# Re-spacing the late modulation tiles (early set, merge and output phases) and the release of the attention-output bank in the first block

A Trainium2 kernel in raw Bass, reviewed for correctness before it was run.

## The reference

~~~python
import jax, jax.numpy as jnp
from jax import lax
import numpy as np
import math
D_MODEL = 2048
BATCH = 1
SEQ = 256
DEPTH = 1
GMLP_WIDTH = 1024
GMLP_GROUPS = 8
GMLP_GROUP_DIM = GMLP_WIDTH // GMLP_GROUPS
CHUNK = 128
ATTN_HEADS = 8
HEAD_DIM = 128
ATTN_WIDTH = ATTN_HEADS * HEAD_DIM
Q_LORA_RANK = 512
IDX_HEADS = 16
IDX_HEAD_DIM = 64
IDX_ROPE_DIM = 32
INDEX_TOPK = 256
QUERY_BLOCK = 128
ROPE_THETA = 10000.0
FFN_HIDDEN = -(-8 * D_MODEL // (3 * 256)) * 256
N_MOD = 6
NORM_EPS = 1e-6
COL_UV = 0
COL_QLAT = COL_UV + 2 * GMLP_WIDTH
COL_K = COL_QLAT + Q_LORA_RANK
COL_V = COL_K + ATTN_WIDTH
COL_KIDX = COL_V + ATTN_WIDTH
COL_IDXW = COL_KIDX + IDX_HEAD_DIM
COL_GATE = COL_IDXW + IDX_HEADS
IN_COLS = COL_GATE + 2 * D_MODEL
def rms_norm(x, g):
    xf = x.astype(jnp.float32)
    y = xf * lax.rsqrt(jnp.mean(xf * xf, axis=-1, keepdims=True) + NORM_EPS)
    return (y * g.astype(jnp.float32)).astype(x.dtype)
def layer_norm(x, g, b):
    xf = x.astype(jnp.float32)
    mu = jnp.mean(xf, axis=-1, keepdims=True)
    xc = xf - mu
    var = jnp.mean(xc * xc, axis=-1, keepdims=True)
    return (xc * lax.rsqrt(var + NORM_EPS) * g.astype(jnp.float32) + b.astype(jnp.float32)).astype(x.dtype)
def rope_tables(seq, dim):
    inv = 1.0 / (ROPE_THETA ** (jnp.arange(0, dim, 2, dtype=jnp.float32) / dim))
    ang = jnp.arange(seq, dtype=jnp.float32)[:, None] * inv[None, :]
    return jnp.cos(ang), jnp.sin(ang)
def apply_rope(x, cos, sin):
    xf = x.astype(jnp.float32)
    half = xf.shape[-1] // 2
    x1, x2 = xf[..., :half], xf[..., half:]
    c = cos[None, :, None, :]
    s = sin[None, :, None, :]
    return jnp.concatenate([x1 * c - x2 * s, x2 * c + x1 * s], axis=-1).astype(x.dtype)
def apply_partial_rope(x, cos, sin):
    return jnp.concatenate([apply_rope(x[..., :IDX_ROPE_DIM], cos, sin), x[..., IDX_ROPE_DIM:]], axis=-1)
def gmlp_spatial_gating(uv, ln_g, ln_b, w_s, b_s):
    B, S, _ = uv.shape
    z = jax.nn.gelu(uv)
    u, v = z[..., :GMLP_WIDTH], z[..., GMLP_WIDTH:]
    v = layer_norm(v, ln_g, ln_b)
    v = v.reshape(B, S // CHUNK, CHUNK, GMLP_GROUPS, GMLP_GROUP_DIM)
    causal = jnp.tril(jnp.ones((CHUNK, CHUNK), dtype=bool))
    w = jnp.where(causal[None], w_s, 0).astype(v.dtype)
    sv = jnp.einsum('gts,bcsgd->bctgd', w, v) + b_s.T.astype(v.dtype)[None, None, :, :, None]
    return u * sv.reshape(B, S, GMLP_WIDTH)
def dsa_attention(q, k, v, q_idx, k_idx, idx_w):
    B, S, H, Dh = q.shape
    topk = min(INDEX_TOPK, S // 4)
    n_blocks = S // QUERY_BLOCK
    key_pos = jnp.arange(S)
    scale = HEAD_DIM ** -0.5
    gather = jax.vmap(lambda kk, ii: kk[ii])
    def one_block(i):
        t0 = i * QUERY_BLOCK
        qb = lax.dynamic_slice_in_dim(q, t0, QUERY_BLOCK, axis=1)
        qib = lax.dynamic_slice_in_dim(q_idx, t0, QUERY_BLOCK, axis=1)
        wb = lax.dynamic_slice_in_dim(idx_w, t0, QUERY_BLOCK, axis=1)
        q_pos = t0 + jnp.arange(QUERY_BLOCK)
        causal = key_pos[None, :] <= q_pos[:, None]
        logits = jnp.einsum('bqhd,bsd->bqhs', qib, k_idx).astype(jnp.float32)
        score = jnp.einsum('bqhs,bqh->bqs', jax.nn.relu(logits), wb.astype(jnp.float32))
        score = jnp.where(causal[None], score, -jnp.inf)
        _, sel = lax.top_k(score, topk)
        valid = sel <= q_pos[None, :, None]
        k_sel = gather(k, sel)
        v_sel = gather(v, sel)
        att = jnp.einsum('bqhd,bqkhd->bhqk', qb, k_sel).astype(jnp.float32) * scale
        att = jnp.where(valid[:, None], att, -jnp.inf)
        p = jax.nn.softmax(att, axis=-1).astype(v.dtype)
        return jnp.einsum('bhqk,bqkhd->bqhd', p, v_sel)
    out = lax.map(one_block, jnp.arange(n_blocks))
    return out.transpose(1, 0, 2, 3, 4).reshape(B, S, H * Dh)
def first_inputs(seed: int = 0) -> dict:
    key = jax.random.key(seed)
    ks = iter(jax.random.split(key, 32))
    f32 = jnp.float32
    def nrm(shape, scale):
        return jax.random.normal(next(ks), shape, f32) * scale
    def gain(shape):
        return 1.0 + 0.1 * jax.random.normal(next(ks), shape, f32)
    L = DEPTH
    return {
        "x": nrm((BATCH, SEQ, D_MODEL), 1.0),
        "c": nrm((BATCH, D_MODEL), 1.0),
        "w_mod": nrm((L, D_MODEL, N_MOD * D_MODEL), 0.5 * D_MODEL ** -0.5),
        "b_mod": nrm((L, N_MOD * D_MODEL), 0.01),
        "g_pre_mix": gain((L, D_MODEL)),
        "g_post_mix": gain((L, D_MODEL)),
        "w_in": nrm((L, D_MODEL, IN_COLS), D_MODEL ** -0.5),
        "gmlp_ln_g": gain((L, GMLP_WIDTH)),
        "gmlp_ln_b": nrm((L, GMLP_WIDTH), 0.02),
        "gmlp_w_s": nrm((L, GMLP_GROUPS, CHUNK, CHUNK), CHUNK ** -0.5),
        "gmlp_b_s": gain((L, GMLP_GROUPS, CHUNK)),
        "q_lat_norm_g": gain((L, Q_LORA_RANK)),
        "w_q_up": nrm((L, Q_LORA_RANK, ATTN_WIDTH), Q_LORA_RANK ** -0.5),
        "w_qidx_up": nrm((L, Q_LORA_RANK, IDX_HEADS * IDX_HEAD_DIM), Q_LORA_RANK ** -0.5),
        "kidx_ln_g": gain((L, IDX_HEAD_DIM)),
        "kidx_ln_b": nrm((L, IDX_HEAD_DIM), 0.02),
        "w_proj_a": nrm((L, GMLP_WIDTH, D_MODEL), GMLP_WIDTH ** -0.5),
        "w_proj_b": nrm((L, ATTN_WIDTH, D_MODEL), ATTN_WIDTH ** -0.5),
        "w_out": nrm((L, D_MODEL, D_MODEL), D_MODEL ** -0.5),
        "g_pre_ffn": gain((L, D_MODEL)),
        "g_post_ffn": gain((L, D_MODEL)),
        "w_ffn_gate": nrm((L, D_MODEL, FFN_HIDDEN), D_MODEL ** -0.5),
        "w_ffn_up": nrm((L, D_MODEL, FFN_HIDDEN), D_MODEL ** -0.5),
        "w_ffn_down": nrm((L, FFN_HIDDEN, D_MODEL), FFN_HIDDEN ** -0.5),
    }
def first_block(x, c, w_mod, b_mod, g_pre_mix, g_post_mix, w_in, gmlp_ln_g, gmlp_ln_b, gmlp_w_s, gmlp_b_s,
              q_lat_norm_g, w_q_up, w_qidx_up, kidx_ln_g, kidx_ln_b, w_proj_a, w_proj_b, w_out,
              g_pre_ffn, g_post_ffn, w_ffn_gate, w_ffn_up, w_ffn_down):
    B, S, D = x.shape
    cos_a, sin_a = rope_tables(S, HEAD_DIM)
    cos_i, sin_i = rope_tables(S, IDX_ROPE_DIM)
    idx_w_scale = (IDX_HEADS ** -0.5) * (IDX_HEAD_DIM ** -0.5)
    for l in range(DEPTH):
        mod = (c @ w_mod[l] + b_mod[l]).reshape(B, N_MOD, D)
        shift_m, scale_m, gate_m = mod[:, 0, None], mod[:, 1, None], mod[:, 2, None]
        shift_f, scale_f, gate_f = mod[:, 3, None], mod[:, 4, None], mod[:, 5, None]
        h = rms_norm(x, g_pre_mix[l]) * (1 + scale_m) + shift_m
        proj = h @ w_in[l]
        y_a = gmlp_spatial_gating(proj[..., COL_UV:COL_QLAT], gmlp_ln_g[l], gmlp_ln_b[l],
                                  gmlp_w_s[l], gmlp_b_s[l])
        q_lat = rms_norm(proj[..., COL_QLAT:COL_K], q_lat_norm_g[l])
        q = apply_rope((q_lat @ w_q_up[l]).reshape(B, S, ATTN_HEADS, HEAD_DIM), cos_a, sin_a)
        k = apply_rope(proj[..., COL_K:COL_V].reshape(B, S, ATTN_HEADS, HEAD_DIM), cos_a, sin_a)
        v = proj[..., COL_V:COL_KIDX].reshape(B, S, ATTN_HEADS, HEAD_DIM)
        q_idx = apply_partial_rope((q_lat @ w_qidx_up[l]).reshape(B, S, IDX_HEADS, IDX_HEAD_DIM), cos_i, sin_i)
        k_idx = layer_norm(proj[..., COL_KIDX:COL_IDXW], kidx_ln_g[l], kidx_ln_b[l])
        k_idx = apply_partial_rope(k_idx[:, :, None, :], cos_i, sin_i)[:, :, 0, :]
        idx_w = proj[..., COL_IDXW:COL_GATE] * idx_w_scale
        y_b = dsa_attention(q, k, v, q_idx, k_idx, idx_w)
        gates = jax.nn.sigmoid(proj[..., COL_GATE:])
        merged = gates[..., :D] * (y_a @ w_proj_a[l]) + gates[..., D:] * (y_b @ w_proj_b[l])
        mix_out = merged @ w_out[l]
        x = x + gate_m * rms_norm(mix_out, g_post_mix[l])
        h2 = rms_norm(x, g_pre_ffn[l]) * (1 + scale_f) + shift_f
        f = (jax.nn.silu(h2 @ w_ffn_gate[l]) * (h2 @ w_ffn_up[l])) @ w_ffn_down[l]
        x = x + gate_f * rms_norm(f, g_post_ffn[l])
    return x
DEPTH_2 = 2
N_A_LAYERS = DEPTH_2 // 2
N_B_LAYERS = DEPTH_2 - N_A_LAYERS
RMS_EPS = 1e-6
E_A = D_MODEL
POOL_WINDOWS = (2, 4, 8, 16)
N_POOL_GROUPS = len(POOL_WINDOWS)
POOL_GROUP_DIM = E_A // N_POOL_GROUPS
HEADS_PER_GROUP = D_MODEL // HEAD_DIM
DILATED_PAIRS = ((128, 1), (512, 4), (2048, 16))
N_DIL_GROUPS = len(DILATED_PAIRS)
E_B = HEADS_PER_GROUP * HEAD_DIM
NEG_INF = -1e30
def rmsnorm(x, g):
    xf = x.astype(jnp.float32)
    inv = lax.rsqrt(jnp.mean(xf * xf, axis=-1, keepdims=True) + RMS_EPS)
    return (xf * inv).astype(x.dtype) * g
def rope_tables_2(seq):
    inv_freq = 1.0 / (ROPE_THETA ** (jnp.arange(0, HEAD_DIM, 2, dtype=jnp.float32) / HEAD_DIM))
    ang = jnp.arange(seq, dtype=jnp.float32)[:, None] * inv_freq[None, :]
    return jnp.cos(ang), jnp.sin(ang)
def apply_rope_2(t, cos, sin):
    tf = t.astype(jnp.float32)
    t1, t2 = tf[..., : HEAD_DIM // 2], tf[..., HEAD_DIM // 2:]
    c, s = cos[None, :, None, :], sin[None, :, None, :]
    return jnp.concatenate([t1 * c - t2 * s, t2 * c + t1 * s], axis=-1).astype(t.dtype)
def multiscale_causal_pool(u):
    b, s, _ = u.shape
    u4 = u.reshape(b, s, N_POOL_GROUPS, POOL_GROUP_DIM)
    csum = jnp.cumsum(u4.astype(jnp.float32), axis=1)
    csum = jnp.concatenate([jnp.zeros_like(csum[:, :1]), csum], axis=1)
    win = jnp.asarray(POOL_WINDOWS, dtype=jnp.int32)
    t1 = jnp.arange(1, s + 1, dtype=jnp.int32)[:, None]
    lower = jnp.maximum(t1 - win[None, :], 0)
    c_lo = csum[:, lower, jnp.arange(N_POOL_GROUPS)[None, :], :]
    count = jnp.minimum(t1, win[None, :]).astype(jnp.float32)
    mean = (csum[:, 1:] - c_lo) / count[None, :, :, None]
    return (mean - u4.astype(jnp.float32)).astype(u.dtype)
def dilated_window_attention(q, k, v, window, dilation):
    b, s, h, hd = q.shape
    d = dilation
    nb = window // dilation
    m = s // d
    nblk = -(-m // nb)
    m_pad = nblk * nb
    def residues(t):
        return t.reshape(b, m, d, h, hd).transpose(0, 2, 3, 1, 4)
    qr, kr, vr = residues(q), residues(k), residues(v)
    qb = jnp.pad(qr, ((0, 0), (0, 0), (0, 0), (0, m_pad - m), (0, 0))).reshape(b, d, h, nblk, nb, hd)
    kv_pad = ((0, 0), (0, 0), (0, 0), (nb, m_pad - m), (0, 0))
    kp = jnp.pad(kr, kv_pad).reshape(b, d, h, nblk + 1, nb, hd)
    vp = jnp.pad(vr, kv_pad).reshape(b, d, h, nblk + 1, nb, hd)
    kb = jnp.concatenate([kp[:, :, :, :-1], kp[:, :, :, 1:]], axis=4)
    vb = jnp.concatenate([vp[:, :, :, :-1], vp[:, :, :, 1:]], axis=4)
    scores = jnp.einsum('bdhnqc,bdhnkc->bdhnqk', qb, kb).astype(jnp.float32) * (1.0 / math.sqrt(hd))
    r_idx = jnp.arange(nb)[:, None]
    c_idx = jnp.arange(2 * nb)[None, :]
    band = (c_idx >= r_idx) & (c_idx <= r_idx + nb)
    blk = jnp.arange(nblk)[:, None, None]
    mask = band[None] & (blk * nb + c_idx[None] >= nb)
    scores = jnp.where(mask[None, None, None], scores, NEG_INF)
    lse = jax.nn.logsumexp(scores, axis=-1)
    p = jnp.exp(scores - lse[..., None]).astype(v.dtype)
    out = jnp.einsum('bdhnqk,bdhnkc->bdhnqc', p, vb)
    out = out.reshape(b, d, h, m_pad, hd)[:, :, :, :m]
    lse = lse.reshape(b, d, h, m_pad)[:, :, :, :m]
    out = out.transpose(0, 3, 1, 2, 4).reshape(b, s, h, hd)
    lse = lse.transpose(0, 3, 1, 2).reshape(b, s, h)
    return out, lse
def second_inputs(seed: int = 0) -> dict:
    key = jax.random.key(seed)
    ks = jax.random.split(key, 13)
    f32 = jnp.float32
    x = jax.random.normal(ks[0], (BATCH, SEQ, D_MODEL), f32)
    norm_a = 1.0 + 0.1 * jax.random.normal(ks[1], (N_A_LAYERS, D_MODEL), f32)
    w_in_a = jax.random.normal(ks[2], (N_A_LAYERS, D_MODEL, 2 * E_A), f32) * D_MODEL ** -0.5
    w_grp_a = jax.random.normal(ks[3], (N_A_LAYERS, N_POOL_GROUPS, POOL_GROUP_DIM, POOL_GROUP_DIM), f32) * POOL_GROUP_DIM ** -0.5
    scale_a = 1.0 + 0.1 * jax.random.normal(ks[4], (N_A_LAYERS, E_A), f32)
    w_out_a = jax.random.normal(ks[5], (N_A_LAYERS, E_A, D_MODEL), f32) * E_A ** -0.5
    norm_kv = 1.0 + 0.1 * jax.random.normal(ks[6], (D_MODEL,), f32)
    w_k = jax.random.normal(ks[7], (D_MODEL, E_B), f32) * D_MODEL ** -0.5
    w_v = jax.random.normal(ks[8], (D_MODEL, E_B), f32) * D_MODEL ** -0.5
    norm_b = 1.0 + 0.1 * jax.random.normal(ks[9], (N_B_LAYERS, D_MODEL), f32)
    w_in_b = jax.random.normal(ks[10], (N_B_LAYERS, D_MODEL, N_DIL_GROUPS * E_B + E_B), f32) * D_MODEL ** -0.5
    w_out_b = jax.random.normal(ks[11], (N_B_LAYERS, E_B, D_MODEL), f32) * E_B ** -0.5
    norm_f = 1.0 + 0.1 * jax.random.normal(ks[12], (D_MODEL,), f32)
    return {"x": x, "norm_a": norm_a, "w_in_a": w_in_a, "w_grp_a": w_grp_a, "scale_a": scale_a,
            "w_out_a": w_out_a, "norm_kv": norm_kv, "w_k": w_k, "w_v": w_v, "norm_b": norm_b,
            "w_in_b": w_in_b, "w_out_b": w_out_b, "norm_f": norm_f}
def second_block(x, norm_a, w_in_a, w_grp_a, scale_a, w_out_a, norm_kv, w_k, w_v, norm_b, w_in_b, w_out_b, norm_f):
    b, s, _ = x.shape
    cos, sin = rope_tables_2(s)
    k_shared = None
    v_shared = None
    for layer in range(DEPTH_2):
        if layer < N_A_LAYERS:
            i = layer
            hdn = rmsnorm(x, norm_a[i])
            proj = hdn @ w_in_a[i]
            u, gate = proj[..., :E_A], proj[..., E_A:]
            pooled = multiscale_causal_pool(u)
            y = jnp.einsum('bsgc,gcd->bsgd', pooled, w_grp_a[i]).reshape(b, s, E_A) * scale_a[i]
            x = x + (y * jax.nn.silu(gate)) @ w_out_a[i]
            if layer == N_A_LAYERS - 1:
                kv_in = rmsnorm(x, norm_kv)
                k_shared = apply_rope_2((kv_in @ w_k).reshape(b, s, HEADS_PER_GROUP, HEAD_DIM), cos, sin)
                v_shared = (kv_in @ w_v).reshape(b, s, HEADS_PER_GROUP, HEAD_DIM)
        else:
            i = layer - N_A_LAYERS
            hdn = rmsnorm(x, norm_b[i])
            proj = hdn @ w_in_b[i]
            q_all = proj[..., : N_DIL_GROUPS * E_B].reshape(b, s, N_DIL_GROUPS, HEADS_PER_GROUP, HEAD_DIM)
            gate = proj[..., N_DIL_GROUPS * E_B:]
            outs = []
            lses = []
            for g, (window, dilation) in enumerate(DILATED_PAIRS):
                q = apply_rope_2(q_all[:, :, g], cos, sin)
                o_g, lse_g = dilated_window_attention(q, k_shared, v_shared, window, dilation)
                outs.append(o_g)
                lses.append(lse_g)
            alpha = jax.nn.softmax(jnp.stack(lses, axis=0), axis=0)
            merged = jnp.sum(alpha[..., None].astype(x.dtype) * jnp.stack(outs, axis=0), axis=0)
            merged = merged.reshape(b, s, E_B)
            x = x + (merged * jax.nn.silu(gate)) @ w_out_b[i]
    return rmsnorm(x, norm_f)
def setup_inputs(seed=0):
    out = dict(first_inputs(seed))
    for name, value in second_inputs(seed + 1).items():
        if name != "x":
            out[name + "_2"] = value
    return out
def reference(
    x, c, w_mod, b_mod, g_pre_mix, g_post_mix, w_in, gmlp_ln_g, gmlp_ln_b, gmlp_w_s, gmlp_b_s,
    q_lat_norm_g, w_q_up, w_qidx_up, kidx_ln_g, kidx_ln_b, w_proj_a, w_proj_b, w_out, g_pre_ffn,
    g_post_ffn, w_ffn_gate, w_ffn_up, w_ffn_down, norm_a_2, w_in_a_2, w_grp_a_2, scale_a_2,
    w_out_a_2, norm_kv_2, w_k_2, w_v_2, norm_b_2, w_in_b_2, w_out_b_2, norm_f_2,
):
    x = first_block(
        x, c, w_mod, b_mod, g_pre_mix, g_post_mix, w_in, gmlp_ln_g, gmlp_ln_b, gmlp_w_s,
        gmlp_b_s, q_lat_norm_g, w_q_up, w_qidx_up, kidx_ln_g, kidx_ln_b, w_proj_a, w_proj_b,
        w_out, g_pre_ffn, g_post_ffn, w_ffn_gate, w_ffn_up, w_ffn_down,
    )
    return second_block(
        x, norm_a_2, w_in_a_2, w_grp_a_2, scale_a_2, w_out_a_2, norm_kv_2, w_k_2, w_v_2,
        norm_b_2, w_in_b_2, w_out_b_2, norm_f_2,
    )
_drawn_inputs = setup_inputs
def setup_inputs(seed=0):
    import zlib
    import numpy as np
    out = dict(_drawn_inputs(seed))
    spreads = {}
    factors = {'gmlp_ln_b': 8.0, 'kidx_ln_b': 5.438, 'norm_kv_2': 3.58, 'norm_b_2': 3.432}
    for name, (base, spread) in spreads.items():
        noise = np.random.default_rng([zlib.crc32(name.encode()), seed]).standard_normal(out[name].shape)
        drawn = base * np.exp(spread * noise) if base else spread * noise
        out[name] = __import__('jax').numpy.asarray(drawn.astype(out[name].dtype))
    for name, factor in factors.items():
        out[name] = (out[name] * factor).astype(out[name].dtype)
    return out
~~~

## The kernel before

This version passed the check below.

Parts that the change does not touch are left out, as marked.

~~~python
from contextlib import ExitStack, contextmanager
import numpy as np
import concourse.bass as bass
from concourse import mybir
F32 = mybir.dt.float32
F32R = mybir.dt.float32r
BF16 = mybir.dt.bfloat16
ALU = mybir.AluOpType
ACT = mybir.ActivationFunctionType
AX_X = mybir.AxisListType.X
P = 128
TT = 2
T = TT * P
D = 2048
KD = D // P
N = 512
UNIT = 1024
RING = 4
GW = 1024
HEADS1, HEADS2, HD = 8, 16, 128
QLAT = 512
IH, IDIM, IROPE = 16, 64, 32
TOPK = 64
FFN = 5632
FT = FFN // N
FK = FFN // P
NG = 3
WINDOWS = (2, 4, 8, 16)
HN = NG * HD
EPS = 1e-6
SCALE = HD ** -0.5
IDX_SCALE = IH ** -0.5 * IDIM ** -0.5
BIG = 1e30
TAKEN = -3e38
START_BLOCKS = 8
LATE_BLOCKS = 16
FM, FM_COLS = {}, 0
for _name, _cols in (("c", KD), ("b_mod", 96), ("g_pre_mix", KD), ("g_post_mix", KD), ("qlat_g", 4),
                     ("g_pre_ffn", KD), ("g_post_ffn", KD), ("norm_a", KD), ("scale_a", KD),
                     ("norm_kv", KD), ("norm_b", KD), ("b_s", 8)):
    FM[_name] = FM_COLS
    FM_COLS += _cols
GATE_M, SCALE_F, SHIFT_F, GATE_F = (4 * (START_BLOCKS + 4 * i) for i in range(4))
A_UNITS = 4 * 19 + 8 + 8 * 8 + 4 * 8 + 4 * 8 + FT * 16 + 4 * (FK // 2) + 4 * 20 + 3 * 32
Q_HEADS = 4
Q_TILES = HEADS2 // Q_HEADS * NG
B_UNITS = Q_TILES * 8
C_UNITS = 64
QUARTERS = 4
START_UNITS = QUARTERS * KD
SUMS = QUARTERS + 1
QUARTER_PE = 3
START_PE = tuple(range(8)) + (12, 14, 15) + tuple(q * KD + kt for q in range(1, 4) for kt in range(KD - QUARTER_PE, KD))
QUADRANTS = 4
FIRST_UNITS = 4
TURN_BANKS = 0, 1, 2, 0, 1, 2, 2, 2
HALF_TILES = KD // 2
def start_used(m):
    return m - sum(tile < m for tile in START_PE)
START_USED = start_used(START_UNITS)
HALF_SUMS = HALF_TILES, START_PE.index(KD - 1) + 2
SUMMED = {m: i + 1 + (0 if m < KD - 1 else max(1, m // KD)) for i, m in enumerate(START_PE)}
def quarter_sums(q):
    return HALF_SUMS[1] + q * (QUARTER_PE + 1)
assert SUMMED[KD - 1] == HALF_SUMS[1] and all(SUMMED[q * KD + KD - 1] == quarter_sums(q) - 1 for q in range(1, QUARTERS))
PHASE = 19
PARTS = 8
PHASE3 = (QUARTERS - 1) * PHASE
(LATENT3, KIDX3, K3, V3, K3B, V3B, QI3, UV3, QI3B, UV3B, Q3, UU3, Q3B, UU3B, GATES0) = (
    PHASE3 + i for i in (0, 2, 3, 5, 7, 9, 11, 13, 15, 17, 19, 21, 23, 25, 27))
MERGE0, OUT0, FFN0 = GATES0 + 64, GATES0 + 96, GATES0 + 128
LOGITS0 = UV3B
SPATIAL0 = GATES0 + 15
HEAD_AT = [GATES0 + 23 + 4 * head for head in range(HEADS1)]
TURN0 = GATES0 + 57
assert HEAD_AT[-1] + 5 < TURN0
FFN_MOD = 9
def spaced(first, units, n):
    return [first + i * units // n for i in range(n)]
EARLY = 8
LATE = [PHASE3 + i for i in range(EARLY)]
LATE += spaced(GATES0 + 20, 44, 44) + spaced(MERGE0, 32, 24) + spaced(OUT0, 24, 20) + spaced(FFN0 + 8, 128, 32)
LATE_WIDE = LATE_BLOCKS // 2
assert len(LATE) == len(set(LATE)) == LATE_WIDE * KD and LATE == sorted(LATE)
FIRST_AT = {5: 1, 6: 2, 7: 2, 8: 1, 9: 1, 10: 1, 11: 1, 12: 1, 13: 1, 14: 2, 15: 1, 16: 2}
START_AT = {}
for _unit, _n in FIRST_AT.items():
    _kt = sum(n for unit, n in FIRST_AT.items() if unit < _unit)
    START_AT[_unit] = [(1, _kt + i) for i in range(_n)]
for _q in range(1, QUARTERS - 1):
    for _kt in range(KD):
        START_AT[_q * PHASE + _kt] = [(_q + 1, _kt)]
assert sum(len(tiles) for tiles in START_AT.values()) == (QUARTERS - 1) * KD
START_SLOTS, LATE_SLOTS = 6, 4
RING_LATE = (LATE_WIDE - 2) * KD
assert LATE[RING_LATE - 1] < FFN0 <= LATE[RING_LATE]
MODS = {unit: 1 for unit in LATE[RING_LATE:]}
LATE_SUMS = [LATE[b * KD + KD - 1] for b in range(LATE_WIDE)]
TAKES = [unit + 4 for unit in LATE_SUMS]
RING_MODS = START_UNITS + RING_LATE
STREAM = RING_MODS + 2 * KD + A_UNITS
NARROW = [q * PHASE + PHASE - 1 for q in range(QUARTERS - 1)] + [KIDX3]
TILES_BEFORE_GATES = (QUARTERS - 1) * PARTS + 12
TILES_BEFORE_MERGE = TILES_BEFORE_GATES + 8
TILES_BEFORE_OUT = TILES_BEFORE_MERGE + 8
TILES_BEFORE_DOWN = TILES_BEFORE_OUT + 4 + 2 * FT
TILES_BEFORE_OUT_A = TILES_BEFORE_DOWN + 4 + 8
TILES_BEFORE_OUT_B = TILES_BEFORE_OUT_A + 4 + 8 + Q_TILES + 4
Y_TURNED_AT = 2, 4, 6
MERGED_TAKEN_AT = [MERGE0 + 8 * j + 19 for j in range(3)]
KX_COPIED = KD // 2 + 1
TOK_TURNED = KX_COPIED + 2, KX_COPIED + 4, KX_COPIED + 7, KX_COPIED + 9
QUERY_TILES_ROTATED = 6
COPIES_BEFORE_K2 = TOK_TURNED[3] + 4 + HEADS1
QB = A_UNITS
SCORES_AT = {h: QB + 24 * (h // Q_HEADS + 1) + 9 + 6 * (h % Q_HEADS) for h in range(HEADS2)}
TURNED_HEADS = 12
OUT_AT = {h: at + (4 if h >= TURNED_HEADS else 8 if h == TURNED_HEADS - 1 else 10) for h, at in SCORES_AT.items()}
GATE_B = QB + B_UNITS
MOVED = 16 * 16
GATE_TAKEN_AT = [GATE_B + 8 * t + 18 for t in range(3)]
class Counts:
    def __init__(self):
        self.n, self.turn, self.steps = {}, None, {}
    def at(self, name, div=1):
        n = self.n.get(name, 0) // div
        step = self.steps.get(name, 0)
        if self.turn is None or not step:
            return n
        assert step % div == 0
        return self.turn * (step // div) + n
    def up(self, name, k=1, div=1):
        self.n[name] = self.n.get(name, 0) + k
        return self.at(name, div)
    def slot(self, name, ring):
        assert self.turn is None or self.steps.get(name, 0) % ring == 0, name
        return self.n.get(name, 0) % ring
    @contextmanager
    def loop(self, engine, turns, **steps):
        first = dict(self.n)
        self.steps = steps
        with engine.Fori(0, turns) as turn:
            self.turn = turn
            yield turn
        self.turn, self.steps = None, {}
        done = {k: v - first.get(k, 0) for k, v in self.n.items() if v != first.get(k, 0)}
        assert done == steps, (done, steps)
        for k, s in steps.items():
            self.n[k] = first.get(k, 0) + turns * s
def two_blocks(nc, x_in, fm_in, row_in, table_in, mask1_in, mask2_in, pool_in, ws_in, kidx_in,
               wa, wb, wc, out):
    with ExitStack() as ctx:
        def sem(name):
            return ctx.enter_context(nc.semaphore(name))
        top = [nc.sbuf_base + 127 & ~127]
        def sb(name, shape, dt=F32, at=None):
            size = int(np.prod(shape[1:])) * (2 if dt == BF16 else 4)
            if at is None:
                at = top[0] + 31 & ~31
                top[0] = at + size
            return nc.alloc_sbuf_tensor_at(name, shape, dt, offset=at)
        raw = sb("raw", [P, RING, UNIT])
        hi = sb("hi", [P, RING, UNIT], F32R)
        lo = sb("lo", [P, RING, UNIT], F32R)
        x_at = top[0]
        x = sb("x", [P, TT, D])
        tok_at = top[0]
        tok = sb("tok", [P, 2, TT, N])
        junk_x = sb("junk_x", [P, TT, D], BF16, at=tok_at)
        junk = sb("junk", [P, TT, N], BF16)
        ident = sb("ident", [P, P])
        fm = sb("fm", [P, FM_COLS])
        modfm = sb("modfm", [P, 96])
        fA = sb("fA", [P, KD])
        fG = sb("fG", [P, KD])
        ropeC = sb("ropeC", [P, TT, HD])
        ropeS = sb("ropeS", [P, TT, HD])
        iropeC = sb("iropeC", [P, TT, IROPE])
        iropeS = sb("iropeS", [P, TT, IROPE])
        ones = sb("ones", [P, 1])
        ssq = sb("ssq", [P, TT])
        ssqp = sb("ssqp", [P, TT, 4])
        var = sb("var", [P, TT])
        std = sb("std", [P, TT])
        rstd = sb("rstd", [P, TT])
        rstd2 = sb("rstd2", [P, TT])
        stats = sb("stats", [P, TT, 2, 6])
        mv = sb("mv", [P, TT, 2])
        nmax = sb("nmax", [P, TT])
        esum = sb("esum", [P, TT])
        resum = sb("resum", [P, TT])
        best8 = sb("best8", [P, TT, 8])
        sgt = sb("sgt", [P, TT, N])
        h_at = top[0]
        Hh = sb("Hh", [P, KD, T], F32R)
        Hl = sb("Hl", [P, KD, T], F32R)
        free = top[0]
        KB = 1024
        kT = sb("kT", [P, HEADS1, T], at=free)
        k_part = sb("k_part", [P, 2, TT, N], at=free + 16 * KB)
        v = sb("v", [P, TT, GW], at=free + 8 * KB)
        qT = sb("qT", [P, HEADS1, T], at=free + 16 * KB)
# ... lines 203 to 243 left out
        gate_rows = nc.dram_tensor("gate_rows", (2, KD, P), F32, kind="Internal").ap()
# ... lines 245 to 286 left out
        acc = ctx.enter_context(nc.psum_tensor("acc", [P, 4, N], F32))
        tb = ctx.enter_context(nc.psum_tensor("tb", [P, 4, N], F32))
# ... lines 289 to 447 left out
        def _(sp):
# ... lines 449 to 468 left out
            def load_late(i):
                if i < EARLY:
                    load_start(START_UNITS + i)
                    return
                if i == EARLY:
                    sp.wait_ge(unit_used, RING + Q3B + 2)
                if i == EARLY + 2:
                    sp.wait_ge(gmlp_ready, 4)
                if i >= EARLY + LATE_SLOTS:
                    sp.wait_ge(mod_used, START_USED + i - LATE_SLOTS + 1)
                s = (i - EARLY) % LATE_SLOTS
                sp.dma_start(late_raw[s][:], wa[START_UNITS + i]).then_inc(late_loaded[s], 16)
            def stream(w, first, units):
# ... lines 482 to 494 left out
            for m in range(HALF_TILES + FIRST_UNITS - 1, KD):
                load_start(m)
            for unit in range(FIRST_UNITS - 1, FFN0):
                for q, kt in START_AT.get(unit, ()):
                    load_start(q * KD + kt)
                if unit in LATE:
                    load_late(LATE.index(unit))
                load(wa[RING_MODS + unit][:, 0:4 * 80 if unit in NARROW else UNIT])
            stream(wa, RING_MODS + FFN0, STREAM)
            stream(wb, 0, B_UNITS)
            stream(wc, 0, C_UNITS)
# ... lines 506 to 629 left out
        def _(act):
# ... lines 631 to 685 left out
            def store_gate(i):
                act.wait_ge(row_ready, c.up("row"))
                act.activation(gate_row[:], tb[0:KD, 2, 0:P], ACT.Copy).then_inc(row_copied, 1)
                act.wait_ge(row_copied, i + 1)
                act.sem_inc(tb_free[2], 1)
                act.dma_start(gate_rows[i], gate_row[:]).then_inc(gate_stored, 16)
            def load_gate(dst, i):
# ... lines 693 to 785 left out
            split_to(K3B + 1)
            act.wait_ge(mod_used, START_USED + EARLY)
            take_hi_tile(qlath, 0, lambda j: vec("qlat_g", j))
            split_to(QI3 + 1)
# ... lines 790 to 806 left out
            for i in range(IH):
# ... lines 808 to 825 left out
                if i == 12:
                    root()
            for upto in range(GATES0 + 10, MERGE0 + 6):
                split_to(upto)
                n, since = divmod(upto - GATES0 - 11, 8)
                exp_of, since_exp = divmod(upto - HEAD_AT[0] - 5, 4)
                turn_of, since_turn = divmod(upto - HEAD_AT[0] - 7, 4)
# ... lines 833 to 842 left out
                if between == 0 and 0 <= n_y < 3:
                    finished(GATES0 + 57 + 2 * n_y)
                    act.wait_ge(y_moved, MOVED * (n_y + 1))
                    for tt in range(TT):
                        act.activation(Hh[:, 4 * n_y:4 * n_y + 4, tt * P:(tt + 1) * P].rearrange("p k (i t) -> p k i t", i=4),
                                       y_half(n_y, tt), ACT.Copy).then_inc(y_hi, 1)
                if upto >= MERGE0 + 4:
                    act.wait_ge(tr_split, c.up("split"))
                    take_hi(Hh, 12 + 2 * (upto - MERGE0 - 4), upto % 2)
                if since == 0 and n >= 0:
                    finished(GATES0 + 8 * n + 7)
                    read_out(lambda tt: sg[:, tt, n * N:(n + 1) * N], n % 2, ACT.Sigmoid)
            for j in range(3):
                if j == 1:
                    split_to(MERGE0 + 25)
                    store_gate(0)
                split_to(MERGED_TAKEN_AT[j])
                act.wait_ge(merged_moved, MOVED * (j + 1))
                for tt in range(TT):
                    act.activation(mergedh[:, 4 * j:4 * j + 4, tt * P:(tt + 1) * P].rearrange("p k (i t) -> p k i t", i=4), merged_half(j % 2, tt),
                                   ACT.Copy).then_inc(merged_hi, 1)
            split_to(MERGE0 + 38)
            take_hi_tile(mergedh, 12)
            load_gate(gm1, 0)
# ... lines 867 to 870 left out
            for t in range(3):
                split_to(OUT0 + 8 * t + 11)
                square_tile(t % 2, t)
                if t == 0:
                    load_root()
                split_to(OUT0 + 8 * t + 13)
                for tt in range(TT):
                    square_mix(t, tt)
                if t == 1:
                    split_to(OUT0 + 25)
                    act.wait_ge(mod_used, START_USED + RING_LATE)
                    act.dma_start(x[:], x_in).then_inc(x_loaded, 16)
            split_to(FFN0)
            base = c.up("base")
            def square_out(tt):
# ... lines 886 to 896 left out
            def scaled_quad(tt, i, js):
# ... lines 898 to 901 left out
                if 3 in js:
                    act.wait_ge(xq_ready, c.at("xq"))
                    act.sem_inc(tb_free[b], 1)
            def round_quad(tt, i):
                act.wait_ge(xq_ready, 4 * (2 * tt + i + 1))
# ... lines 907 to 911 left out
            def take_scaled(k):
# ... lines 913 to 916 left out
                act.wait_ge(xq_ready, c.at("xq"))
                act.sem_inc(tb_free[b], 1)
                act.activation(Hh[:, 2 * k:2 * k + 2, :], xq[:, 2 * k:2 * k + 2, :], ACT.Copy).then_inc(x_rounded, 1)
            square_out(0)
# ... lines 921 to 923 left out
            scaled_quad(0, 0, (0, 1))
            finished(FFN0 - 1)
            square_out(1)
            scaled_quad(0, 0, (2, 3))
# ... lines 928 to 957 left out
            def hidden(n, turned):
# ... lines 959 to 961 left out
                read_out(lambda tt: sgt[:, tt, :], 0, ACT.Silu)
            split_to(FFN0 + 12)
            tile_done()
            read_out(lambda tt: sgt[:, tt, :], 0, ACT.Silu)
# ... lines 966 to 987 left out
            def scaled_x3(tt, i):
# ... lines 989 to 993 left out
                act.wait_ge(x3q_ready, c.up("x3q", 4))
                act.sem_inc(tb_free[b], 1)
            def round_x3(tt, i):
                at = slice(tt * P, (tt + 1) * P)
# ... lines 998 to 1228 left out
        def _(dve):
# ... lines 1230 to 1233 left out
            def split(units, n_wide=UNIT):
                for _ in range(units):
# ... lines 1236 to 1238 left out
                    for q, kt in START_AT.get(c.n.get("unit", 0), ()):
                        if q * KD + kt not in START_PE:
                            start_unit(q, kt)
                    if c.n.get("unit", 0) in LATE:
                        late_unit(LATE.index(c.n["unit"]))
                    r, s = c.slot("raw", RING), c.slot("unit", RING)
                    dve.wait_ge(hi_ready, c.up("unit"))
# ... lines 1246 to 1252 left out
            def late_unit(i):
# ... lines 1254 to 1259 left out
                else:
                    if block < LATE_WIDE - 2:
                        dve.wait_ge(mod_used, START_USED + i)
                    else:
                        dve.wait_ge(unit_split, c.n["late"])
                if i < EARLY:
                    m = START_UNITS + i
                    dve.wait_ge(start_loaded[m % START_SLOTS], 16 * (m // START_SLOTS + 1))
                    w = start_raw[m % START_SLOTS][:]
                elif block < LATE_WIDE - 2:
                    s = (i - EARLY) % LATE_SLOTS
                    dve.wait_ge(late_loaded[s], 16 * ((i - EARLY) // LATE_SLOTS + 1))
                    w = late_raw[s][:]
                else:
# ... lines 1274 to 1489 left out
                        split_to((q + 1) * PHASE + 2)
                    add_part(q, part, part % 2, q * PHASE + 2 * part + 3)
            dve.wait_ge(const_in, 5 * 16)
            split_to(V3)
            dve.tensor_copy(x_mean[:], var[:])
            chain(dve.tensor_scalar(floor[:], var[:], -1.0, EPS, ALU.mult, ALU.add))
            dve.wait_ge(ssq_ready, c.up("ssq"))
            rms(QLAT)
            for tt in range(TT):
                dve.tensor_scalar(tok[:, 0, tt, :], tb[:, tt, :], rstd[:, tt:tt + 1], None, ALU.mult)\
                    .then_inc(tb_free[tt], 1)
            split_to(K3B + 1)
            add_part(QUARTERS - 1, 0, 0, K3 + 1)
            for tt in range(TT):
                dve.wait_ge(acc_free[tt], (QUARTERS - 1) * PARTS // 2 + 2)
            rotate(None, lambda tt: tok[:, 1, tt, :], 4, HD, HD // 2, ropeC, ropeS, src=lambda tt: part_at(0, tt))
            split_to(V3B)
            take_lo_tile(qlatl, qlath, 0, lambda j: vec("qlat_g", j))
            split_to(V3B + 1)
            add_part(QUARTERS - 1, 2, 1, V3 + 1)
            split_to(QI3)
            dve.wait_ge(tb_free[2], 1 + TURN_BANKS.count(2) + 2)
            layer_norm_stats(lambda tt, _: kx[:, tt, 0:IDIM], (0,))
            split_to(QI3 + 1)
            add_part(QUARTERS - 1, 1, 0, K3B + 1)
            split_to(QI3 + 2)
            add_part(QUARTERS - 1, 3, 1, V3B + 1)
            split_to(UV3 + 1)
            for tt in range(TT):
                dve.wait_ge(acc_free[tt], (QUARTERS - 1) * PARTS // 2 + 3)
            rotate(None, lambda tt: tok[:, 0, tt, :], 4, HD, HD // 2, ropeC, ropeS, src=lambda tt: part_at(1, tt))
            def turn_query(t):
                split_to(QI3 + 4 * t + 5)
                tile_done(3)
                dve.wait_ge(tr_copy, TOK_TURNED[t])
                dve.wait_ge(tok_ready, t + 2)
                tile = lambda tt: tok[:, (t + 1) % 2, tt, :]
                if t < 2:
                    rotate(0, tile, 8, IDIM, IROPE // 2, iropeC, iropeS)
                else:
                    rotate(0, tile, 4, HD, HD // 2, ropeC, ropeS)
            def add_uv(part):
                last = UV3 + 4 * (part - 4) + 1
                add_part(QUARTERS - 1, part, 1, last)
                dve.wait_ge(acc_free[3], TILES_BEFORE_GATES // 2 - 4 + part - 3 + 1)
                dve.sem_inc(uv_summed, 1)
            turn_query(0)
            split_to(UV3B + 1)
            add_uv(4)
            turn_query(1)
            keys = (slice(T, T + P), slice(0, T))
            dve.wait_ge(kidx_ready, 1)
            for i in range(IH):
                split_to(LOGITS0 + 4 + i)
                if i in (1, 5, 9):
                    add_uv(5 + i // 4)
                if i in (3, 7):
                    turn_query(2 + i // 4)
                tt, h = i % 2, i - i % 2
                w = P if tt == 0 else T
                dve.wait_ge(relu_ready, i + 1)
                weight = lambda j: kx[:, tt, IDIM + h + j:IDIM + h + j + 1]
                if h == 0:
                    ins = dve.tensor_scalar(score[:, keys[tt]], rl[:, tt, 0:w], weight(0), None, ALU.mult)
                else:
                    ins = dve.scalar_tensor_tensor(score[:, keys[tt]], rl[:, tt, 0:w], weight(0), score[:, keys[tt]],
                                                   ALU.mult, ALU.add)
                chain(ins)
                dve.scalar_tensor_tensor(score[:, keys[tt]], rl[:, tt, w:2 * w], weight(1), score[:, keys[tt]],
                                         ALU.mult, ALU.add).then_inc(relu_read, 1)
                if i == 12:
                    dve.wait_ge(z_ready, 2)
                    layer_norm_stats(lambda tt, i: z[:, tt, i * N:(i + 1) * N], (0, 1))
            split_to(GATES0 + 10)
            dve.wait_ge(row_loaded, 4 * 16)
            for tt in range(TT):
                ins = dve.scalar_tensor_tensor(z[:, tt, 0:GW], z[:, tt, 0:GW], mv[:, tt, 0:1], ln_g[:], ALU.subtract, ALU.mult)
            chain(ins)
            split_to(GATES0 + 11)
            for tt in range(TT):
                ins = dve.scalar_tensor_tensor(z[:, tt, 0:GW], z[:, tt, 0:GW], rstd[:, tt:tt + 1], ln_b[:], ALU.mult, ALU.add)
            ins.then_inc(v_normed, 1)
            def gate_u(first):
                for g in range(first, first + 4):
                    b = g // 2 % 2
                    if g % 2 == 0:
                        dve.wait_ge(gmlp_ready, c.up("gmlp"))
                    ug = z[:, :, GW + g * P:GW + (g + 1) * P]
                    ins = dve.scalar_tensor_tensor(ug, tb[:, b, (g % 2) * T:(g % 2 + 1) * T].rearrange("p (t d) -> p t d", t=TT),
                                                   vec("b_s", g), ug, ALU.add, ALU.mult)
                    if g % 2 == 1:
                        ins.then_inc(tb_free[b], 1)
            dve.wait_ge(relu_read, IH)
            diagonal = (slice(T, T + P), slice(P, T))
            for tt in range(TT):
                ins = dve.tensor_tensor(score[:, diagonal[tt]], score[:, diagonal[tt]], mask1[:], ALU.add)
            chain(ins)
            left = score
            for r in range(TOPK // 8):
                split_to(GATES0 + 12 + 3 * r // 2)
                if r == 5:
                    dve.wait_ge(z_ready, 4)
                    gate_u(0)
                for tt in range(TT):
                    ins = dve.max(best8[:, tt, :], left[:, keys[tt]])
                chain(ins)
                for tt in range(TT):
                    ins = dve.match_replace(work[:, keys[tt]], best8[:, tt, :], left[:, keys[tt]], TAKEN)
                chain(ins)
                left = work
            split_to(SPATIAL0 + 8)
            gate_u(4)
            chain(dve.tensor_scalar(selb[:], work[:], TAKEN, -BIG, ALU.not_equal, ALU.mult))
            for tt in range(TT):
                ins = dve.tensor_tensor(selb[:, diagonal[tt]], selb[:, diagonal[tt]], mask1[:], ALU.add)
            def attended(head):
                dve.wait_ge(o_ready, c.up("o"))
                for tt in range(TT):
                    ins = dve.tensor_scalar(O1[:, tt, cols(head * HD, HD)], tb[:, 2, tt * P:(tt + 1) * P],
                                            resum[:, tt:tt + 1], None, ALU.mult)
                ins.then_inc(tb_free[2], 1)
            for head in range(HEADS1 + 1):
                if head < HEADS1:
                    split_to(HEAD_AT[head] + 5)
                    dve.wait_ge(tr_copy, COPIES_BEFORE_K2 - HEADS1 + head)
                    dve.wait_ge(s_ready, c.up("s"))
                    masked_scores(att1, [(att1[:, keys[tt]], tb[:, 0, keys[tt]], selb[:, keys[tt]], tb_free[0] if tt else None)
                                         for tt in range(TT)], [(tt, keys[tt]) for tt in range(TT)])
                if head > 0:
                    split_to(HEAD_AT[head - 1] + 10)
                    attended(head - 1)
                if head < HEADS1:
                    split_to(HEAD_AT[head] + 8)
                    dve.wait_ge(exp_ready, c.up("exp"))
                    chain(dve.reciprocal(resum[:], esum[:]))
                if head in Y_TURNED_AT:
                    n = Y_TURNED_AT.index(head)
                    if n == 0:
                        dve.wait_ge(tr_copy, COPIES_BEFORE_K2 - HEADS1)
                        dve.wait_ge(tok_ready, QUERY_TILES_ROTATED)
                    else:
                        dve.wait_ge(y_moved, MOVED * n)
                    for tt in range(TT):
                        src = z[:, tt, GW + n * N:GW + (n + 1) * N] if n < 2 else O1[:, tt, 0:N]
                        ins = dve.transpose(head_major(tt), src.rearrange("p (k j c) -> p j k c", k=4, j=4))
                    ins.then_inc(y_blocks, 1)
            def merge_a(j):
                split_to(MERGE0 + 8 * j + 7)
                tile_done(3)
                if j == 0:
                    dve.wait_ge(y_split, 3)
                if j > 1:
                    dve.wait_ge(merged_split, j - 1)
                for tt in range(TT):
                    dve.tensor_tensor(tok[:, j % 2, tt, :], acc[:, tt, :], sg[:, tt, cols(j * N, N)], ALU.mult)\
                        .then_inc(acc_free[tt], 1)
            def merge_b(j):
                split_to(MERGE0 + 8 * j + 11)
                tile_done(3)
                if j > 0:
                    dve.wait_ge(merged_moved, MOVED * j)
                for tt in range(TT):
                    dve.tensor_tensor(sgt[:, tt, :], acc[:, 2 + tt, :], sg[:, tt, cols(j * N + D, N)], ALU.mult)\
                        .then_inc(acc_free[2 + tt], 1)
                for tt in range(TT):
                    dve.wait_ge(acc_free[2 + tt], j + (TILES_BEFORE_MERGE // 2 + 2))
                    ins = dve.tensor_tensor(tok[:, j % 2, tt, :], tok[:, j % 2, tt, :], sgt[:, tt, :], ALU.add)
                if j < 3:
                    ins.then_inc(merged_tok, 1)
                    dve.wait_ge(merged_tok, j + 1)
                    turn_blocks(head_major, merged_blocks, j % 2)
                else:
                    ins.then_inc(tok_ready, 1)
            for k in range(2):
                split_to(MERGE0 + k + 5)
                dve.wait_ge(tr_hi, c.up("hi"))
                take_lo(Hl, Hh, 12 + 2 * k, k)
            add_bias(GATE_M, KD)
            gated_gain(GATE_M, "g_post_mix")
            for j in range(4):
                merge_a(j)
                merge_b(j)
            split_to(MERGE0 + 38)
            take_lo_tile(mergedl, mergedh, 12)
            def gated_tile(dst_of, gains, pair, col, done=None):
                dve.wait_ge(gate_loaded, 16 if gains is gm1 else 32)
                for tt in range(TT):
                    dve.wait_ge(evac, c.up("evac"))
                    ins = dve.tensor_tensor(dst_of(tt, col // N), acc[:, 2 * pair + tt, :], gains[:, cols(col, N)], ALU.mult)
                    ins.then_inc(acc_free[2 * pair + tt], 1)
                    if done is not None:
                        dve.wait_ge(acc_free[2 * pair + tt], TILES_BEFORE_OUT // 2 + col // N // 2 + 2)
                        dve.sem_inc(done, 1)
            def add_normed(src):
                sum_squares()
                rms(D)
                for n in (slice(0, D // 2), slice(D // 2, D)):
                    for tt in range(TT):
                        dve.scalar_tensor_tensor(x[:, tt, n], src[:, tt, n], rstd[:, tt:tt + 1], x[:, tt, n], ALU.mult, ALU.add)\
                            .then_inc(x_ready, 1)
            for t in range(3):
                split_to(OUT0 + 8 * t + 11)
                gated_tile(lambda tt, i: mix[:, tt, chunk(i)], gm1, t % 2, t * N, mix_ready)
            def cross_sum(i, tt):
                dve.wait_ge(mix_ready, TT * i + tt + 1)
                if i > 0:
                    dve.wait_ge(crossed, TT * (i - 1) + tt + 1)
                dve.scalar_tensor_tensor(sgt[:, tt, :], mix[:, tt, chunk(i)], 2.0 / D, x[:, tt, chunk(i)], ALU.mult, ALU.mult,
                                         accum_out=xmix[:, tt, i:i + 1]).then_inc(crossed, 1)
            split_to(OUT0 + 29)
            dve.wait_ge(x_loaded, 16)
            for i in range(3):
                for tt in range(TT):
                    cross_sum(i, tt)
                split(1)
            add_bias(SCALE_F, 2 * KD)
            dve.scalar_tensor_tensor(fA[:], modfm[:, SCALE_F:SCALE_F + KD], 1.0, vec("g_pre_ffn", 0, KD), ALU.add, ALU.mult)
            base_of(slice(0, TT))
            def add_x(tt, i):
                dve.scalar_tensor_tensor(x[:, tt, chunk(i)], mix[:, tt, chunk(i)], rstd[:, tt:tt + 1], x[:, tt, chunk(i)],
                                         ALU.mult, ALU.add).then_inc(x2_ready, 1)
            def scale_x(tt, i):
                dve.tensor_scalar(mix[:, tt, chunk(i)], x[:, tt, chunk(i)], rstd2[:, tt:tt + 1], None, ALU.mult).then_inc(xn_ready, 1)
            def gained(tt):
                dve.wait_ge(half_squared, c.up("squared"))
                dve.tensor_tensor(mix[:, tt, chunk(3)], acc[:, 2 + tt, :], gm1[:, chunk(3)], ALU.mult).then_inc(mix_ready, 1)
                cross_sum(3, tt)
                dve.sem_inc(acc_free[2 + tt], 1)
                half_inverse(rstd, tt)
            def summed(tt):
                dve.wait_ge(crossed, TT * 3 + tt + 1)
                dve.tensor_reduce(cross[:, tt:tt + 1], xmix[:, tt, :], AX_X, ALU.add)
                dve.wait_ge(mix_squared, TT * 3 + tt + 1)
                chain(dve.tensor_reduce(quad[:, tt:tt + 1], mixsq[:, tt, :], AX_X, ALU.add))
                chain(dve.scalar_tensor_tensor(poly[:, tt:tt + 1], quad[:, tt:tt + 1], rstd[:, tt:tt + 1], cross[:, tt:tt + 1], ALU.mult, ALU.add))
                dve.tensor_scalar(poly[:, tt:tt + 1], poly[:, tt:tt + 1], rstd[:, tt:tt + 1], floor[:, tt:tt + 1], ALU.mult, ALU.max)\
                    .then_inc(poly_ready, 1)
            c.up("half")
            gained(0)
            summed(0)
            add_x(0, 0)
# ... lines 1731 to 1775 left out
            def hidden(units=6):
# ... lines 1777 to 1784 left out
                split(10)
            hidden(FFN0 + 18 - c.n["unit"])
            for n in range(1, FFN_MOD):
                hidden_lo(n - 1, TT * (n - 1))
# ... lines 1789 to 1824 left out
            dve.wait_ge(x3q_more, 4)
            dve.sem_inc(tb_free[1], 1)
            last_chunk(0)
            split_x3(0, 0)
# ... lines 1829 to 1861 left out
            def pooled_group(g, first=8):
# ... lines 1863 to 1868 left out
                for b in range(2):
                    dve.sem_inc(tb_free[2 + b], 1)
                now = uT[:]
                for i in range(g + 1):
# ... lines 1873 to 1898 left out
                for tt in range(TT):
                    dve.sem_inc(tb_free[2 + tt], 1)
                if g < 3:
                    turn_blocks(head_major, z_blocks, 1)
# ... lines 1903 to 1908 left out
            def y2_add(t):
# ... lines 1910 to 1915 left out
                for tt in range(TT):
                    dve.sem_inc(acc_free[2 * e + tt], 1)
            def y2_lo(t, b):
                dve.wait_ge(y2_hi, 2 * t + b + 1)
# ... lines 1920 to 2012 left out
            def attended(head):
# ... lines 2014 to 2020 left out
                else:
                    chain(ins)
                    dve.sem_inc(tb_free[2], 1)
            def gated(i):
                split_to(GATE_B + 8 * i + 12)
# ... lines 2026 to 2108 left out
        def _(pe):
            c = Counts()
            pe.sem_inc(unit_used, RING)
            pe.sem_inc(hi_ready, FIRST_UNITS)
            pe.sem_inc(unit_split, FIRST_UNITS)
            for b in range(4):
                pe.sem_inc(acc_free[b], 1)
                pe.sem_inc(tb_free[b], 1)
            def products(dst, h, l, k, s, kts, n, first, last, remainder, between=None):
                for i in range(kts):
# ... lines 2119 to 2423 left out
            def after_gate(u):
                if u == GATES0:
                    turned(0)
                if LOGITS0 <= u < LOGITS0 + IH:
# ... lines 2428 to 2443 left out
            for n in range(HEADS1):
                tile(Hh, Hl, n % 2, 8, after={i: (lambda u=GATES0 + 8 * n + i: after_gate(u)) for i in range(8)})
            split_now = lambda: taken(0, 1)
            tile(Hh, Hl, 0, 4, before={0: lambda: pe.wait_ge(y_split, 1), 2: lambda: pe.wait_ge(y_split, 2)},
# ... lines 2448 to 2456 left out
            for t in range(3):
                tile(mergedh, mergedl, t % 2, 8, before=merged_parts if t == 0 else {}, after=hooks if t == 0 else {})
            assert LATE_SUMS[LATE_WIDE - 3] < FFN0 - RING
            def turn_quad(tt, i):
                b = 2 * tt + i
# ... lines 2462 to 2746 left out
_INS = ["x", "fm", "row", "table", "mask1", "mask2", "pool", "ws", "kidx", "wa", "wb", "wc"]
def kernel(**inputs):
# ... lines 2749 to 2752 left out
    for name, v in zip(_INS, _layout({k: np.asarray(v) for k, v in inputs.items()})):
        arrays[f"in_{name}_dram"] = v
        args.append(nc.dram_tensor(f"in_{name}_dram", v.shape, mybir.dt.from_np(v.dtype), kind="ExternalInput").ap())
    out = nc.dram_tensor("out_0_dram", (1, T, D), F32, kind="ExternalOutput").ap()
# ... lines 2757 to 2760 left out
~~~

## The change

The modulation weight tiles that follow the start tiles are streamed in beside the main weights. This version puts six of them, one per start slot, into the three free units at the end of the third phase and the first three units of the fourth. The two displaced tiles go to the merge and output phases, so the total stays at 128. The per-head attention normalisation on the Vector engine now waits for its own result before it hands the PSUM bank back.

~~~diff
--- before.py
+++ after.py
@@ -76,11 +76,11 @@
 assert HEAD_AT[-1] + 5 < TURN0
 FFN_MOD = 9
 def spaced(first, units, n):
     return [first + i * units // n for i in range(n)]
-EARLY = 8
-LATE = [PHASE3 + i for i in range(EARLY)]
-LATE += spaced(GATES0 + 20, 44, 44) + spaced(MERGE0, 32, 24) + spaced(OUT0, 24, 20) + spaced(FFN0 + 8, 128, 32)
+EARLY = 6
+LATE = [PHASE3 - 3 + i for i in range(EARLY)]
+LATE += spaced(GATES0 + 20, 44, 44) + spaced(MERGE0, 32, 25) + spaced(OUT0, 24, 21) + spaced(FFN0 + 8, 128, 32)
 LATE_WIDE = LATE_BLOCKS // 2
 assert len(LATE) == len(set(LATE)) == LATE_WIDE * KD and LATE == sorted(LATE)
 FIRST_AT = {5: 1, 6: 2, 7: 2, 8: 1, 9: 1, 10: 1, 11: 1, 12: 1, 13: 1, 14: 2, 15: 1, 16: 2}
 START_AT = {}
@@ -1606,9 +1606,10 @@
                 dve.wait_ge(o_ready, c.up("o"))
                 for tt in range(TT):
                     ins = dve.tensor_scalar(O1[:, tt, cols(head * HD, HD)], tb[:, 2, tt * P:(tt + 1) * P],
                                             resum[:, tt:tt + 1], None, ALU.mult)
-                ins.then_inc(tb_free[2], 1)
+                chain(ins)
+                dve.sem_inc(tb_free[2], 1)
             for head in range(HEADS1 + 1):
                 if head < HEADS1:
                     split_to(HEAD_AT[head] + 5)
                     dve.wait_ge(tr_copy, COPIES_BEFORE_K2 - HEADS1 + head)
~~~

## The check

The check is the build for the chip, then a run in the instruction-level simulator with its race detector on. The run must end, and the outputs must be finite and agree with the reference within bounds. The ways it can end:

A. it passes
B. a data race: two accesses to the same memory (SBUF, PSUM or DRAM) that nothing orders, a PSUM bank conflict among them
C. a semaphore race: a wait that different increments can meet, or an increment or clear that is not ordered with a wait and can change what the wait sees
D. deadlock or hang: instructions wait on each other for ever, whether the build finds the cycle, the simulator stops, or the run times out
E. NaN or inf turns up in an output or on the way
F. wrong values: finite, but they differ from the reference by more than the check allows
G. a read of memory that was never written or still holds another tile's data, or an access out of bounds
H. the build refuses the kernel: no space, an operand or instruction that the hardware rules do not allow, or a check of the builder such as low-precision accumulation
I. the chip stops the program with an error

## The review, before the run

**Counts.** `LATE` has 6 + 44 + 25 + 21 + 32 = 128 = `LATE_WIDE * KD` entries. `PHASE3` is 57, so the early units are 54..59. `START_AT` ends at unit 53, so none coincides with a start tile. `spaced(MERGE0, 32, 25)` ends at MERGE0+30 and `spaced(OUT0, 24, 21)` at OUT0+22. The list is sorted and unique. `LATE[95]` = OUT0+22 is below FFN0 and `LATE[96]` = FFN0+8, so the `RING_LATE` assert holds. Units 56 and 59 are also in `NARROW`, but that only sets the width of the main unit, not of the late tile; unit 59 was both before.

**Start slots.** Tiles 64..69 reuse the slots of 58..63. Tiles 58..60 are used by the Vector engine at units 48..50, and 61..63 by TensorE. `load_start` already handled both kinds. SP now waits for tile 61 before it loads unit 57. Quarter 3's modulation is apparently needed by the unit 57 product, so TensorE should use tile 61 from units already loaded.

**Overlay of the start slots.** `act.wait_ge(mod_used, START_USED + EARLY)` means 44 + 6. Six tiles over six slots cover every slot before `qlath` is written.

**Late ring.** The slot is `(i - EARLY) % LATE_SLOTS`, and the wait `START_USED + i - LATE_SLOTS + 1` covers tile i-4. The first ring load stays at GATES0+20, with the `Q3B` and `gmlp_ready` guards keyed to `EARLY`. DRAM indices do not move.

**Sums and takes.** The `LATE_SUMS` before FFN0 become GATES0+29, +45, +61, MERGE0+16, OUT0+4, OUT0+22, and takes come four units later. `add_bias(GATE_M, KD)` runs at MERGE0+6, after the take at GATES0+49. `add_bias(SCALE_F, 2 * KD)` runs near FFN0, after OUT0+26. Block 2's take crosses from GATES0+63 to MERGE0+1. This is safe if the TensorE hooks look up the lists, as the names suggest.

**Vector-engine self-ordering.** The Trainium skill's "VectorE: DVE Perf Modes" says the drain does not order a same-engine read after write without a semaphore. This kernel partly relies on `late_unit` waiting on `mod_used` from the previous late tile. That wait sits in an `else`, apparently skipped at the first tile of a block.

Block starts move from GATES0+28, +44, +60 to +30, +46, +62. `attended(3)` reads `resum` at GATES0+45, and `reciprocal(resum)` follows at +47. Only units 45 and 46 lie between, and 46 is now a block start, so the old write-after-read order would be gone. `chain(ins)` followed by `dve.sem_inc(tb_free[2], 1)` closes exactly this. It still gives one increment per head, after completion.

**Other places that could lose the same accident:**
- The unchained `selb` diagonal write at GATES0+23 precedes its read at +28. Units 24..27 stay inside block 0, so the waits remain.
- Units 60..64 lose their late tiles. The `rstd` read at 62 precedes the rewrite at 68, with `acc_free` self-waits at 65. The copies of `var` precede `chain(...floor...)`. `tok[:, 1]` is written after those same waits.
- `merge_b` orders `sgt` and `tok` through `acc_free` and `merged_tok`.
- `cross_sum` orders its writes through `crossed`.

**Least trusted place.** This is `late_unit(0)`, now at unit 54. Its block-start wait, if any, is in the omitted lines. If it shares one accumulator with quarter 3, that quarter's TensorE sum must have read it first. With an explicit wait, the sum must be issued by unit 53, or the Vector engine blocks before splitting 54 and TensorE starves. With no wait, the order rested on the take before unit 57, and the move exposes a race. A second accumulator makes both harmless. Late blocks 1 to 3 already start one unit after the previous block's sum, which fits alternating accumulators or a prompt sum. The targeted `attended` repair also suggests the new schedule was followed past this point.

**Numerics.** Each block's tiles accumulate in the same order, so values should not change. No dtype or shape changes.

Chances: A 0.67, B 0.13, C 0.03, D 0.10, E 0.01, F 0.03, G 0.01, H 0.01, I 0.01.

Forecast: A

## The result

The version passed the check. It also gave the right result on a Trainium2 chip.

## An earlier try

An earlier version of this change failed with a data race:

~~~text
RaceCondition: Single-core race (core 0)
WRITE(resum_76) without proper synchronization with prior op READ(resum_76) which is DVE instruction #476, but this WRITE is only synchronized with DVE instructions through #474.
Prior Instruction I-6437 : DVE TensorScalarPtr wait:S[o_ready]>=4 out=[dt.float32@O1_86_set+384:[[2048, 128], [1, 128]]] in=[dt.float32@tb_set+1024:[[2048, 128], [1, 128]], dt.float32@resum_76_set:[[2, 128], [1, 1]]] op0=AluOpType.mult reverse0=False op1=AluOpType.bypass reverse1=False apply_transpose=False is_tensor_scalar_addr=False is_scalar_tensor_tensor=False is_tensor_tensor_scan=False negate_second_output=False 
Current Instruction I-6450 : DVE Reciprocal wait:S[exp_ready]>=5 out=[dt.float32@resum_76_set:[[2, 128], [1, 2]]] in=[dt.float32@esum_75_set:[[2, 128], [1, 2]]]  update:S[dve_chain]++1
~~~

From that version to this one:

~~~diff
--- before.py
+++ after.py
@@ -1601,19 +1601,20 @@
             gate_u(4)
             chain(dve.tensor_scalar(selb[:], work[:], TAKEN, -BIG, ALU.not_equal, ALU.mult))
             for tt in range(TT):
                 ins = dve.tensor_tensor(selb[:, diagonal[tt]], selb[:, diagonal[tt]], mask1[:], ALU.add)
             def attended(head):
                 dve.wait_ge(o_ready, c.up("o"))
                 for tt in range(TT):
                     ins = dve.tensor_scalar(O1[:, tt, cols(head * HD, HD)], tb[:, 2, tt * P:(tt + 1) * P],
                                             resum[:, tt:tt + 1], None, ALU.mult)
-                ins.then_inc(tb_free[2], 1)
+                chain(ins)
+                dve.sem_inc(tb_free[2], 1)
             for head in range(HEADS1 + 1):
                 if head < HEADS1:
                     split_to(HEAD_AT[head] + 5)
                     dve.wait_ge(tr_copy, COPIES_BEFORE_K2 - HEADS1 + head)
                     dve.wait_ge(s_ready, c.up("s"))
                     masked_scores(att1, [(att1[:, keys[tt]], tb[:, 0, keys[tt]], selb[:, keys[tt]], tb_free[0] if tt else None)
                                          for tt in range(TT)], [(tt, keys[tt]) for tt in range(TT)])
                 if head > 0:
                     split_to(HEAD_AT[head - 1] + 10)
~~~

## Which parts matter

Each of these was run through the same check:

- the change without its part at lines 80 to 82 (from `EARLY = 8`) of the kernel before: passed the check
- the change without its part at lines 1610 to 1610 (from `ins.then_inc(tb_free[2], 1)`) of the kernel before: failed with a data race ("RaceCondition: Single-core race (core 0) / WRITE(resum_76) without proper synchronization with prior op READ(resum_76) which is DVE instruction #476, but this WRITE is only synchronized with DVE instructions through #474. / Prior Instruction I-6437 : DVE TensorScalarPtr wait:S[o_ready]>=4 out=[dt.float32@O1_86_set+384:[[2048, 128], [1, 128]]] in=[dt.float32@tb_set+1024:[[2048, 128], [1, 128]], dt.float32@resum_76_set:[[2, 128], [1, 1]]] op0=AluOpType.mult reverse0=False op1=AluOpType.bypass reverse1=False apply_transpose=False is_tensor_scalar_addr=False")

## Why

**The reciprocal buffer `resum`.** One `[P, TT]` tile serves every head of the first block. `attended(head)` reads it as a per-partition scalar, and `chain(dve.reciprocal(resum[:], esum[:]))` overwrites it for the next head.

In the first block, `attended(h)` follows `split_to(HEAD_AT[h] + 10)`, which is GATES0+33+4h. The next reciprocal follows `split_to(HEAD_AT[h + 1] + 8)`, which is GATES0+35+4h. Only units 33+4h and 34+4h lie between, counted from GATES0.

The waits on `s_ready` and `exp_ready` concern work that precedes this read. What remains in the lines shown, `hi_ready` in `split` and `late_loaded` in `late_unit` aside, is `dve.wait_ge(mod_used, START_USED + i)` in `late_unit`, which waits for the previous late tile's use. At unit 33+4h that tile came before the read. Of those two waits, only the one at 34+4h can cover it.

That wait stands under an `else`; the condition above it is left out. The runs fit a condition that skips the wait at a block's first tile.

- Before the change, tiles 16, 32 and 48 fell on GATES0+28, +44 and +60. None equals 34+4h for a head that has a successor.
- After it, they fall on +30, +46 and +62. For h = 3, 34+4h is 46. For h = 7 it is 62, but no reciprocal follows.

On that reading exactly one `resum` pair loses its order. The earlier try's message names it: `S[o_ready]>=4` with output `O1_86_set+384` (3·128) is `attended(3)`, and `S[exp_ready]>=5` is the reciprocal of head 4. The write was synchronised only through #474, while the read was #476.

**The repair.** `chain(ins)` followed by `dve.sem_inc(tb_free[2], 1)` orders the read before everything later on the Vector engine. The body of `chain` is left out, but the message shows `update:S[dve_chain]++1` on the chained reciprocal; that it also waits for that count is inferred from its use and from the pass. There is still one increment of `tb_free[2]` per head. The second block's `attended` already used the same two lines, in an `else` branch.

Both parts were tested apart. The new schedule without the `chain` fails with this race. The old schedule with the `chain` passes, so the repair is harmless alone.

A `dve.sem_inc` without the `chain` would be a further slip: the Trainium skill's "PSUM — Partial Sum Buffer" says an increment on a sequencer instruction is no completion signal. Not run.

**Start slots.** `EARLY` is 6 and `START_SLOTS` is 6, so tiles 64..69 take each slot once. Their units 54..59 follow the last `START_AT` unit, 53. The write of `qlath` waits on `START_USED + EARLY`, which is 44 + 6; this fits an overlay of `qlath` on the slots, whose allocation is left out.

**Counts.** 6 + 44 + 25 + 21 + 32 is 128. `LATE[95]` is OUT0+22, below FFN0, and `LATE[96]` is FFN0+8, so the `RING_LATE` assert holds. Had the early tiles been cut to six without the extra two in the merge and output phases, the length assert would have stopped the build (not run).

**What the evidence does not settle.** Whatever keeps `late_unit(0)` at unit 54 clear of quarter 3 is in left-out lines. The pass shows that no race arises there, not by which line. Which instruction #474 is cannot be counted from the code shown.

## On a chip

This version also gave the right result on a Trainium2 chip; the version without the `chain` is not shown on a chip, so whether its race would damage values there is open. The skill page "VectorE: DVE Perf Modes" measured stale same-engine reads after a write, but gives no measurement of a write that follows a read, which was the order here.

## The review in hindsight

The forecast was right. The step that decided it was: "`attended(3)` reads `resum` at GATES0+45, and `reciprocal(resum)` follows at +47. Only units 45 and 46 lie between, and 46 is now a block start". It came from listing the new block starts and laying them beside the head schedule, and the earlier try's message confirms the head, the buffer and the direction. The review then tied the second hunk to that gap and looked for other places that leaned on the same waits, which is what a pass needed.

One support was loose. The skill page it cites speaks of a same-engine read after a write, while the `resum` hazard is a write after a read. The race detector treats that as a race too, so the conclusion stands, but the page does not carry it.

The place named as least trusted, `late_unit(0)` at unit 54, held. It was rightly left as a doubt, since the deciding lines are not shown.

## What to carry to other kernels

When a schedule moves work on an engine, look for pairs of accesses on that engine whose only order was a wait inside the moved work. List the units between the two accesses, before and after, and check that one of them still carries a wait covering the first access. A wait that is skipped at some trips, such as a block's first tile, can leave a single trip unordered while all the others pass. If the repair turns an increment attached to an instruction into a plain one, the instruction's completion has to be waited for first.
